# A change to a kernel

A Trainium2 kernel in raw Bass for eight cores. Each change is traced through the code before it is run; then its result is given, and at the end why.

## The inputs

From the reference program:

~~~python
D_MODEL = 1024
BATCH = 8
SEQ = 2048
DEPTH = 1
DEC_BATCH = 128
DEC_SEQ = 4
PAST_LEN = 16384
HEAD_DIM = 64
A_Q_HEADS = 8
A_KV_HEADS = 2
A_GROUP = A_Q_HEADS // A_KV_HEADS
A_WINDOW = 128
B_DIL = ((128, 1), (512, 4), (2048, 16))
B_SLOTS = 4
B_HEADS = B_SLOTS * len(B_DIL)
BLK = 128
ROPE_THETA = 10000.0
D_FF = ((8 * D_MODEL // 3 + 127) // 128) * 128
CONV_W = 3
ALPHA = (2 * DEPTH) ** 0.25
BETA = (8 * DEPTH) ** -0.25
LN_EPS = 1e-5
NEG = -1e30
SCALE = HEAD_DIM ** -0.5
A_Q = A_Q_HEADS * HEAD_DIM
A_KV = A_KV_HEADS * HEAD_DIM
B_W = B_HEADS * HEAD_DIM
N_PROJ = A_Q + 2 * A_KV + 3 * B_W + 2 * D_MODEL
SPLIT_POINTS = (A_Q, A_Q + A_KV, A_Q + 2 * A_KV, A_Q + 2 * A_KV + B_W,
                A_Q + 2 * A_KV + 2 * B_W, A_Q + 2 * A_KV + 3 * B_W,
                A_Q + 2 * A_KV + 3 * B_W + D_MODEL)
def setup_inputs(seed: int = 0) -> dict:
    key = jax.random.key(seed)
    ks = jax.random.split(key, 20)
    def nrm(k, shape, scale=1.0):
        return jax.random.normal(k, shape, jnp.float32) * scale
    la = min(A_WINDOW, PAST_LEN)
    lb1, lb2, lb3 = (min(w, PAST_LEN) for w, _ in B_DIL)
    bo = B_SLOTS * HEAD_DIM
    return {
        'x_prompt': nrm(ks[0], (BATCH, SEQ, D_MODEL)),
        'x_sample': nrm(ks[1], (DEC_BATCH, DEC_SEQ, D_MODEL)),
        'cache_a': nrm(ks[2], (DEPTH, DEC_BATCH, la, 2, A_KV_HEADS, HEAD_DIM)),
        'cache_b1': nrm(ks[3], (DEPTH, DEC_BATCH, lb1, 2, B_SLOTS, HEAD_DIM)),
        'cache_b2': nrm(ks[4], (DEPTH, DEC_BATCH, lb2, 2, B_SLOTS, HEAD_DIM)),
        'cache_b3': nrm(ks[5], (DEPTH, DEC_BATCH, lb3, 2, B_SLOTS, HEAD_DIM)),
        'state_conv': nrm(ks[6], (DEPTH, DEC_BATCH, CONV_W - 1, D_FF)),
        'w_in': nrm(ks[7], (DEPTH, D_MODEL, N_PROJ), D_MODEL ** -0.5),
        'sink_a': nrm(ks[8], (DEPTH, A_Q_HEADS), 0.5),
        'w_br_a': nrm(ks[9], (DEPTH, A_Q, D_MODEL), A_Q ** -0.5),
        'w_br_b': nrm(ks[10], (DEPTH, bo, D_MODEL), bo ** -0.5),
        'w_o': nrm(ks[11], (DEPTH, D_MODEL, D_MODEL), BETA * D_MODEL ** -0.5),
        'ln1_g': 1.0 + nrm(ks[12], (DEPTH, D_MODEL), 0.02),
        'ln1_b': nrm(ks[13], (DEPTH, D_MODEL), 0.02),
        'w_up': nrm(ks[14], (DEPTH, D_MODEL, 2 * D_FF), D_MODEL ** -0.5),
        'conv_w': nrm(ks[15], (DEPTH, CONV_W, D_FF), CONV_W ** -0.5),
        'conv_b': nrm(ks[16], (DEPTH, D_FF), 0.02),
        'w_down': nrm(ks[17], (DEPTH, D_FF, D_MODEL), BETA * D_FF ** -0.5),
        'ln2_g': 1.0 + nrm(ks[18], (DEPTH, D_MODEL), 0.02),
        'ln2_b': nrm(ks[19], (DEPTH, D_MODEL), 0.02),
    }
~~~

## The kernel

This version passes the check below. Parts that the changes do not touch are left out, as marked.

~~~python
from contextlib import ExitStack
import numpy as np
import concourse.bass as bass
import concourse.mybir as mybir
from concourse.bass_utils import run_bass_kernel_spmd
F32 = mybir.dt.float32
BF16 = mybir.dt.bfloat16
AF = mybir.ActivationFunctionType
ALU = mybir.AluOpType
AX = mybir.AxisListType
MUL, ADD = ALU.mult, ALU.add
NCORES = 8
D = 1024
SEQ = 2048
NB = SEQ // 128
NS = 16
TS = 4
NTS = NS * TS
NT = SEQ + NTS
PAST = 16384
DFF = 2816
NJ = DFF // 128
ALPHA = float(2.0 ** 0.25)
SCALE = 0.125
EPS = 1e-5
class Arena:
    def __init__(self, t, nbytes):
        self.t = t
        self.nbytes = nbytes
        self.off = 0
    def at(self, off):
        self.off = off
# ... lines 33 to 89 left out
IN_SPECS = [
# ... lines 91 to 98 left out
OUT_SPECS = [
# ... lines 100 to 106 left out
def build():
    nc = bass.Bass("TRN2", target_bir_lowering=False)
    K = Shared()
    K.nc = nc
    K.I = {n: nc.dram_tensor(n, s, F32, kind="ExternalInput").ap() for n, s in IN_SPECS}
    K.O = {n: nc.dram_tensor(n, s, F32, kind="ExternalOutput").ap() for n, s in OUT_SPECS}
    K.h_scr = nc.dram_tensor("h_scr", [NT, D], F32).ap()
    with ExitStack() as st:
        K.sem = lambda name: st.enter_context(nc.semaphore(name))
        ARENA_BYTES = 206 * 1024
        K.arena_t = st.enter_context(nc.sbuf_tensor("arena", [128, ARENA_BYTES // 2], BF16))
        K.A = Arena(K.arena_t, ARENA_BYTES)
        sb = lambda name, shape, dt: st.enter_context(nc.sbuf_tensor(name, shape, dt))
        K.ident = sb("ident_sb", [128, 128], F32)
        K.idb = sb("idb", [128, 128], BF16)
        PS = st.enter_context(nc.psum_tensor("psum", [128, 4096], F32))
        K.PS = PS
        K.bank = lambda b, n=512, o=0, p0=0, p1=128: PS[p0:p1, b * 512 + o:b * 512 + o + n]
        K.bank_bf = lambda b: PS[:, b * 512:(b + 1) * 512].bitcast(BF16)
        K.o_scr = nc.dram_tensor("o_scr", [3, SEQ, 264], F32).ap()
        K.d_os = [K.sem("d_os%d" % q) for q in range(4)]
# ... lines 128 to 132 left out
        A = K.A
# ... lines 134 to 141 left out
        K.OFF_OBT = (A.off + 63) // 64 * 64
        K.obT = A.alloc([2, NT], BF16)
        K.OFF_P2T = A.off
        K.KA = A.alloc([NS, 128], BF16)
# ... lines 146 to 188 left out
            def _(sp):
                sample[0](sp)
                mixing[0](sp)
            @block.gpsimd
            def _(pool):
                sample[1](pool)
                mixing[1](pool)
            @block.tensor
            def _(pe):
                sample[2](pe)
                mixing[2](pe)
            @block.vector
            def _(dve):
                sample[3](dve)
                mixing[3](dve)
            @block.scalar
            def _(act):
                sample[4](act)
                mixing[4](act)
    return nc
def front(K):
    nc, A, I, O, PS, bank, bank_bf, idb = K.nc, K.A, K.I, K.O, K.PS, K.bank, K.bank_bf, K.idb
    oaT = K.oaT
    NSB = 2
    A.at(0)
    xT = A.alloc([8, NT], BF16)
    WN = A.alloc([8, 1536], BF16)
    WD = [A.alloc([8, 768], BF16) for _ in range(2)]
    QKN = [A.alloc([9, 128], BF16) for _ in range(4)]
# ... lines 218 to 224 left out
    VN = A.alloc([6, 6, 65], BF16)
# ... lines 226 to 232 left out
    P = [A.alloc([1, 1024], BF16) for _ in range(2)]
    PT = [A.alloc([8, 128], BF16) for _ in range(2)]
# ... lines 235 to 237 left out
    MQ = A.alloc([1, 256], BF16)
# ... lines 239 to 245 left out
    def job(kind, i):
# ... lines 247 to 260 left out
        else:
# ... lines 262 to 275 left out
            if dst is not None:
                jb["outs"] = [(dst[:, 0:256], 0, 256), (dst[:, 256:512], 256, 256)]
                jb["out_k"] = [(0, 256, 256, 0)]
                jb["out_v"] = [(1, 0, 256, 256)]
        jobs.append(jb)
        if kind == "N":
            jb["units"] = [("A", i, 0), ("A", i, 1), ("G0", i, 0)]
# ... lines 283 to 297 left out
    NJB = len(jobs)
# ... lines 299 to 302 left out
    LAG = 3
    for j in range(NJB + LAG):
# ... lines 305 to 312 left out
        for q, u in enumerate(us):
            sl[q].update(unit=len(units), moves=True)
            units.append(u)
        for q in ps:
            sl[min(q, n - 1)]["pieces"].append((j, q))
        for q, e in enumerate(rs):
            sl[max(0, n - len(rs) + q)]["extras"].append(e)
        for q, e in enumerate(xs):
            sl[min(q, n - 1)]["extras"].append(e)
        slots.extend(sl)
    NU = len(units)
    slots += [dict(unit=None, moves=True, pieces=[], extras=[], old=[None, None, None]) for _ in range(3)]
    slots.append(dict(unit=None, moves=False, pieces=[], extras=[], old=[None, None, None]))
    line = [None, None, None]
    for q, sl in enumerate(slots):
        if sl["moves"]:
# ... lines 329 to 331 left out
            if k is not None and units[k][0] == "A" and units[k][2] == 1:
                slots[q + 1]["extras"].append(("T", units[k][1], 0))
    GB = [0, 1, 6, 7]
    use, n_use = {}, 0
    def add_use(key):
        use[key] = len(use)
    add_use(("X", 0, 0))
    for sl in slots:
# ... lines 340 to 345 left out
        for e in sl["extras"]:
            add_use(e)
    keys = list(use)
    n_p, n_r, n_v, piece_at, rope_at, v_at = 0, 0, 0, {}, {}, {}
    for j, jb in enumerate(jobs):
# ... lines 351 to 360 left out
    for j, jb in enumerate(jobs):
        rope_done.append(rope_done[-1] + sum(1 for p in jb["pieces"] if p[2]))
    ko_upto, ko_before = [], []
    for j, jb in enumerate(jobs):
        for q in range(len(jb["pieces"])):
            if (j, q) in rope_at:
                ko_upto.append((ko_upto[-1] if ko_upto else 0) + sum(1 for o in jb["out_k"] if o[0] == q))
    ko_before = [0, 0] + ko_upto[:-2]
    outs_j = [j for j, jb in enumerate(jobs) if jb["outs"]]
# ... lines 370 to 403 left out
    def t_done(e, key):
        eng, n = emptied[key]
        e.wait_ge({"VP": v_P, "VO": v_O, "S": a_T}[eng], n)
    def t_free(e, key):
        u = use[key]
        if u >= 4:
            old = keys[u - 4]
            if old[0] == "M":
                if old[1:] in rope_at:
                    e.wait_ge(v_rp, rope_at[old[1:]] + 1)
                if old[1:] in v_at:
                    e.wait_ge(a_v, v_at[old[1:]])
            else:
                t_done(e, old)
    def turned(e, key):
        e.wait_ge(p_T, n_T[key])
    def t_bank(key):
        return bank_bf(GB[use[key] % 4])
    def w_bank(key, n, o=0, p0=0, p1=128):
        return bank(GB[use[key] % 4], n, o, p0, p1)
    def x_src(pos):
        tb = xorder[pos]
        return I["xp"][tb * 128:(tb + 1) * 128, :] if tb < NB else I["xs"][:, :]
    def x_rows(pos):
        return 128 if xorder[pos] < NB else NTS
    def has_prev(k):
        kind, i, _ = units[k]
        return (kind in ("A", "G0") and i > 0) or (kind == "G1" and i >= 4)
    def u_jobs(k):
        kind, i, _ = units[k]
        name = {"A": "N", "G0": "N", "G1": "D4", "G2": "D16"}[kind]
        return [where[(name, i)]] + ([where[(name, i - (4 if kind == "G1" else 1))]] if has_prev(k) else [])
    def qk(k, c, wh):
        kind, i, cp = units[k]
        back = 0 if not wh else (4 if kind == "G1" else 1)
        T = {"A": QKN[(i - back) % 4], "G0": QKN[(i - back) % 4], "G1": QK4[(i - back) % 8], "G2": QK16[i % 4]}[kind]
        if wh is None:
            return T[:, {"A": 2 * cp, "G0": 5, "G1": 0, "G2": 0}[kind] + c, :]
        return T[:, {"A": 4, "G0": 7 + c, "G1": 2 + c, "G2": 2 + c}[kind], :]
    def val(k, c, jh, wh):
        kind, i, cp = units[k]
        if kind == "A":
            return VN[:, (i - wh) % 6, jh, :]
        if kind == "G0":
            return VN[:, (i - wh) % 6, 2 + 2 * c + jh, :]
        if kind == "G1":
            return V4[:, (i - 4 * wh) % 10, 2 * c + jh, :]
        return V16[:, i % 5, 2 * c + jh, :]
    def width(k):
        return 256 if has_prev(k) else 128
    def s_bank(k, jh):
        return 2 + 2 * (k % NSB) + jh
    def scr_rows(k):
        kind, i, _ = units[k]
        if kind == "G0":
            return K.o_scr[0][i * 128:(i + 1) * 128, :]
        if kind == "G1":
            return K.o_scr[1].rearrange("(m p r) c -> m r p c", p=128, r=4)[i // 4, i % 4]
        return K.o_scr[2].rearrange("(p r) c -> r p c", r=16)[i]
    with nc.Block() as block:
        @block.sync
        def _(sp):
            def load_rope(j):
                if j >= 4:
                    sp.wait_ge(v_rp, rope_done[j - 3])
                sp.dma_start(out=rope[j % 4][:, 0, :], in_=I["rope"][:, jobs[j]["ti"], :, :].rearrange("p a b -> p (a b)")).then_inc(d_rp[j % 4], 16)
# ... lines 470 to 492 left out
            def load_x(pos):
                if pos >= 2:
                    turned(pool, ("X", pos - 2, 0))
                pool.dma_start(out=xbf[pos % 2][0:x_rows(pos), 0, :], in_=x_src(pos)).then_inc(d_x[pos % 2], 16)
            def load_w(q):
                if q < 3:
                    pool.dma_start(out=WN[:, :, q * 512:(q + 1) * 512], in_=I["wN"].rearrange("(kc p) n -> p kc n", p=128)[:, :, q * 512:(q + 1) * 512]).then_inc(d_W[q], 16)
                else:
                    pool.dma_start(out=WD[q - 3][:, :, :], in_=I["wD"].rearrange("(kc p) n -> p kc n", p=128)[:, :, (q - 3) * 768:(q - 2) * 768]).then_inc(d_W[q], 16)
            def load_key(dst, i, sem):
                src = I["cb2"] if i < NS else I["cb3"]
                pool.dma_start(out=dst[:, :, :], in_=src[i % NS].rearrange("(m r) c -> m r c", r=(4 if i < NS else 16))[:, 0:4, 0:256]).then_inc(sem, 16)
# ... lines 505 to 568 left out
            def turn_x(pos):
                key, n = ("X", pos, 0), x_rows(pos)
                pe.wait_ge(d_x[pos % 2], 16 * (pos // 2 + 1))
                t_free(pe, key)
                for kc in range(8):
                    ins = pe.transpose(t_bank(key)[:, kc * 128:kc * 128 + n], xbf[pos % 2][0:n, 0, kc * 128:(kc + 1) * 128], idb[0:n, 0:n])
                ins.then_inc(p_T, 1)
            def turn_r(j, q):
                jb, key = jobs[j], ("R", j, q)
                n, (c0, nch) = jb["n"], jb["R"][q]
                pe.wait_ge(o_rb, rope_done[j + 1])
                t_free(pe, key)
                for h in range(nch):
                    ins = pe.transpose(t_bank(key)[:, h * 128:h * 128 + n], Rb[j % 2][0:n, 0, (c0 + h) * 128:(c0 + h + 1) * 128], idb[0:n, 0:n])
                ins.then_inc(p_T, 1)
            def turn_o(b):
                key = ("T", b, 0)
                pe.wait_ge(o_on, 2 * b + 2)
                t_free(pe, key)
                for c in range(4):
                    ins = pe.transpose(t_bank(key)[:, c * 128:(c + 1) * 128], On[b % 2][:, c, :], idb[:, :])
                ins.then_inc(p_T, 1)
            def piece(j, q):
                jb, key = jobs[j], ("M", j, q)
                n, (c0, nn, nr) = jb["n"], jb["pieces"][q]
                t_done(pe, ("X", xorder.index(jb["xn"]), 0))
                pe.wait_ge(d_W[jb["dW"][q]], 16)
                t_free(pe, key)
                for kc in range(8):
                    ins = pe.matmul(w_bank(key, nn, 0, 0, n), jb["x"](kc), jb["W"][:, kc, c0:c0 + nn], start=(kc == 0), stop=(kc == 7))
                ins.then_inc(p_m, 1)
# ... lines 600 to 617 left out
            def turn_p(k):
                key, w = ("P", k, 0), width(k)
                pe.wait_ge(a_ex, k + 1)
                t_free(pe, key)
                for s in range(4 * w // 128):
                    ins = pe.transpose(t_bank(key)[:, s * 128:(s + 1) * 128], P[k % 2][:, 0, s * 128:(s + 1) * 128], idb[:, :])
                ins.then_inc(p_T, 1)
            def values(k):
                key, nw = ("O", k, 0), width(k) // 128
                t_done(pe, ("P", k, 0))
                for j in u_jobs(k):
                    pe.wait_ge(a_v, v_at[(j, len(jobs[j]["pieces"]) - 1)])
                t_free(pe, key)
                for c in range(2):
                    for jh in range(2):
                        for wh in range(nw):
                            ins = pe.matmul(w_bank(key, 65, (2 * c + jh) * 65), PT[k % 2][:, (jh * 2 + c) * nw + wh, :], val(k, c, jh, wh),
                                            start=(wh == 0), stop=(wh == nw - 1))
                ins.then_inc(p_T, 1)
# ... lines 637 to 655 left out
        def _(dve):
            def largest(k):
                w = width(k)
                S = PS[:, s_bank(k, 0) * 512:s_bank(k, 0) * 512 + 1024].rearrange("p (j x) -> p j x", j=2)[:, :, 0:2 * w].rearrange("p j (c s) -> p j c s", c=2)
                dve.wait_ge(p_S, k + 1)
                if k >= 1:
                    dve.wait_ge(v_nm, k)
                dve.tensor_reduce(out=mx[:, 0, :].rearrange("p (j c) -> p j c", j=2), in_=S, axis=AX.X, op=ALU.max, negate=True).then_inc(v_mx, 1)
# ... lines 664 to 677 left out
            def empty_p(k):
                key, ns = ("P", k, 0), 4 * width(k) // 128
                turned(dve, key)
                dve.tensor_copy(out=PT[k % 2][:, 0:ns, :], in_=t_bank(key).rearrange("p (a b) -> p a b", b=128)[:, 0:ns, :]).then_inc(v_P, 1)
# ... lines 682 to 699 left out
            def empty_o(k):
                key = ("O", k, 0)
                turned(dve, key)
                dve.tensor_copy(out=Os[n_b[k] % 4][:, 0, 0:260], in_=w_bank(key, 260)).then_inc(v_O, 1)
            def denominator(k):
                x = n_a[k]
                t_done(dve, ("O", k, 0))
                dve.wait_ge(a_es, x + 1)
                if x >= 2:
                    dve.wait_ge(o_on, x - 1)
                dve.tensor_tensor(out=dn[x % 2][:, 0, :].rearrange("p (c j) -> p c j", c=2), in0=Ao[x % 2][:, 0, :].rearrange("p (c j d) -> p c j d", c=2, d=65)[:, :, :, 64],
                                  in1=es[x % 2][:, 0, :].rearrange("p (j c) -> p c j", j=2), op=ADD).then_inc(v_dn, 1)
            def invert(k):
                x = n_a[k]
                dve.wait_ge(v_dn, 2 * x + 1)
                dve.reciprocal(out=dn[x % 2][:, 0, :], in_=dn[x % 2][:, 0, :]).then_inc(v_dn, 1)
# ... lines 716 to 737 left out
            def empty_x(pos):
                key = ("X", pos, 0)
                turned(act, key)
                act.copy(out=xT[:, 0:8, xorder[pos] * 128:xorder[pos] * 128 + x_rows(pos)],
                         in_=t_bank(key).rearrange("p (a b) -> p a b", b=128)[:, :, 0:x_rows(pos)]).then_inc(a_T, 1)
# ... lines 743 to 758 left out
            def empty_o(k):
                x = n_a[k]
                turned(act, ("O", k, 0))
                if x >= 2:
                    act.wait_ge(o_on, x - 1)
                act.copy(out=Ao[x % 2][:, 0, :], in_=w_bank(("O", k, 0), 260)).then_inc(a_T, 1)
# ... lines 765 to 780 left out
            def empty_r(j, q):
                jb, key = jobs[j], ("R", j, q)
                c0, nch = jb["R"][q]
                turned(act, key)
                act.copy(out=jb["T"][:, c0:c0 + nch, :], in_=t_bank(key).rearrange("p (a b) -> p a b", b=128)[:, 0:nch, 0:jb["n"]]).then_inc(a_T, 1)
# ... lines 786 to 793 left out
                        copy_v(j, q)
                for kind, a, q in sl["extras"]:
                    if kind == "X":
                        empty_x(a)
                    elif kind == "R":
                        empty_r(a, q)
                    else:
                        turned(act, ("T", a, 0))
                        act.copy(out=oaT[:, 0:4, a * 128:(a + 1) * 128], in_=t_bank(("T", a, 0)).rearrange("p (a b) -> p a b", b=128)[:, 0:4, :]).then_inc(a_T, 1)
def attn_sample(K):
    nc, A, I, bank, bank_bf, PS = K.nc, K.A, K.I, K.bank, K.bank_bf, K.PS
    idb, QS, VS, oaT, obT = K.idb, K.QS, K.VS, K.oaT, K.obT
    KR, NX1 = K.KR, K.NX1
    Kx, smb, sinkr = K.Kx, K.smb, K.sinkr
    KA, K0, Kd = K.KA, K.K0, K.Kd
    A.at(K.OFF_P2T + K.KEYS_BYTES)
    Qsp = A.alloc([10, NS, 32], BF16)
    Qd = A.alloc([10, 128], BF16)
    Pb = A.alloc([2, 1344], BF16)
    Pa = A.alloc([4, 192], F32)
    Pab = A.alloc([4, 192], BF16)
    nsink = A.alloc([1, 4], F32)
    nmA = A.alloc([1, 4], F32)
    esA = A.alloc([1, 4], F32)
    deA = A.alloc([1, 4], F32)
    nmB = A.alloc([1, 2], F32)
    deB = A.alloc([1, 2], F32)
    ob = [A.alloc([2, 256], BF16) for _ in range(2)]
    gm = [A.alloc([2, 4], F32) for _ in range(2)]
    ge = [A.alloc([6, 4], F32) for _ in range(2)]
    gw = [A.alloc([6, 4], F32) for _ in range(2)]
    gd = A.alloc([2, 4], F32)
    assert A.off <= K.OFF_V
    A.at(K.OFF_XT_END)
    Om = [A.alloc([6, 264], F32) for _ in range(2)]
    Sb = A.alloc([2, 1344], F32)
    assert A.off <= 57 * 1024
    VA, V0, Vd, PTa, PTb, VR = K.VA, K.V0, K.Vd, K.PTa, K.PTb, K.VR
    MD, MC, MN = smb[:, 0, 0:512], smb[:, 0, 512:704], smb[:, 0, 704:768]
    qch = [0, 1, 2, 3, 5, 6, 9, 10, 13, 14]
    kch = [4, 4, 4, 4, 7, 8, 11, 12, 15, 16]
    uses = [("A", list(range(0, 8))), ("A", list(range(8, 16)))] + [("g0", list(range(q, q + 4))) for q in range(0, NS, 4)]
    uses += [("g1", [n]) for n in range(NS)] + [("g2", [n]) for n in range(NS)]
    U_A, U_0, U_1, U_2 = 2, 6, 22, 38
    order, emptied, use, n_e = [], [], {}, {"V": 0, "S": 0}
    for u in range(U_2):
        order.append(("K", u))
        if u >= 8 and u % 4 == 0:
            order.append(("M", (u - 8) // 4))
    for key in order:
        eng = "V" if key[0] == "M" or key[1] % 2 == 0 else "S"
        n_e[eng] += 1
        use[key] = len(emptied)
        emptied.append((eng, n_e[eng]))
    NT_ = len(order)
    s_new = lambda pc: {4: bank(4, 64, 256), 5: bank(4, 64, 320), 6: bank(4, 64, 384), 7: bank(4, 64, 448),
                        8: bank(3, 64, 384), 9: bank(3, 64, 448)}[pc]
    s_A = lambda pc, n=192, o=0: bank(2 + pc // 2, n, (pc % 2) * 192 + o)
    d_bank = {("g1", 0): 0, ("g1", 1): 1, ("g2", 0): 5, ("g2", 1): 2}
    def key_place(i):
        return Kx[i] if i < NX1 else Kd[(i - NX1) % KR]
    def spread(pc):
        base = Qsp[:, pc, 0:4, 0:8]
        return bass.AP(tensor=base.tensor, offset=base.offset, ap=[base.ap[0], [32, 4], [136, 4], [1, 8]])
    d_om = [K.sem("d_om%d" % q) for q in range(2)]
    v_gm, v_gs, a_gx, v_g, o_g, v_ob = K.sem("s_vgm"), K.sem("s_vgs"), K.sem("s_agx"), K.sem("s_vg"), K.sem("s_og"), K.sem("s_vob")
    d_m = K.d_m
    d_ka, d_k0, d_kd = K.d_ka, K.d_k0, K.d_kd
    d_va, d_vd = K.d_va, K.d_vd
    o_qz, v_qz, o_qs, a_qs, v_qs = K.sem("o_qz"), K.sem("v_qz"), K.sem("o_qs"), K.sem("a_qs"), K.sem("v_qs")
    p_kt, v_kt, a_kt, p_sc, p_new = K.sem("p_kt"), K.sem("v_kt"), K.sem("a_kt"), K.sem("p_sc"), K.sem("p_new")
    v_nA, a_eA, v_pA = K.sem("v_nA"), K.sem("a_eA"), K.sem("v_pA")
    v_sb, a_sb, v_nB, a_eB, v_rB, v_pB, a_pB = K.sem("v_sb"), K.sem("a_sb"), K.sem("v_nB"), K.sem("a_eB"), K.sem("v_rB"), K.sem("v_pB"), K.sem("a_pB")
    p_pt, v_pt, a_pt = K.sem("p_pt"), K.sem("v_pt"), K.sem("a_pt")
    K.p_pt, K.v_pt, K.a_pt, K.p_sc, K.U_2, K.v_pB, K.a_pB, K.v_ob = p_pt, v_pt, a_pt, p_sc, U_2, v_pB, a_pB, v_ob
    def sync(sp):
        for q in range(4):
            sp.wait_ge(K.d_os[q], 16 * 12)
        for m in range(NB // 2):
            if m >= 2:
                sp.wait_ge(v_ob, 2 * (m - 1))
            for i in range(2):
                b = 2 * m + i
                sp.dma_start(out=Om[m % 2][:, 3 * i:3 * i + 3, :], in_=K.o_scr.rearrange("g n x -> n g x")[b * 128:(b + 1) * 128, :, :]).then_inc(d_om[m % 2], 16)
    def gpsimd(pool):
        pool.memset(Qd[:, :, :], 0.0).then_inc(o_qz, 1)
        pool.wait_ge(o_qz, 1)
        for pc in range(10):
            pool.tensor_copy(out=Qd[0:64, pc, :].rearrange("p (g k j t) -> p g k j t", k=4, j=2, t=4)[:, :, :, 0, :],
                             in_=QS[0:64, qch[pc], :].rearrange("p (k g t) -> p g k t", g=4, t=4)).then_inc(o_qs, 1)
        for ab in range(2):
            pool.dma_start(out=K.Wg0[:, :, ab * 512:(ab + 1) * 512],
                           in_=I["wg"].rearrange("(kc p) n -> p kc n", p=128)[:, :, ab * 1024:ab * 1024 + 512]).then_inc(K.d_wg[0], 16)
        pool.dma_start(out=K.Wbra[:, :, :], in_=I["wbra"].rearrange("(kc p) n -> p kc n", p=128)).then_inc(K.d_wbr, 16)
        pool.dma_start(out=K.Wbrb[:, :, :], in_=I["wbrb"].rearrange("(kc p) n -> p kc n", p=128)).then_inc(K.d_wbr, 16)
        def load_k(i):
            pool.wait_ge(p_sc, U_0 + i - KR + 1)
            src = I["cb2"] if i < NS else I["cb3"]
            pool.dma_start(out=Kd[(i - NX1) % KR][:, :, :],
                           in_=src[i % NS].rearrange("(m r) c -> m r c", r=(4 if i < NS else 16))[:, 0:4, 0:256]).then_inc(d_kd[(i - NX1) % KR], 16)
        def merge(m):
            o = Om[m % 2]
            oh = o[:, :, 0:260].rearrange("p x (h d) -> p x h d", d=65)
            pool.wait_ge(v_g, 4 * m + 4)
            pool.tensor_tensor(out=oh[:, :, :, 0:64], in0=oh[:, :, :, 0:64], in1=gw[m % 2][:, :, :].unsqueeze(3).to_broadcast([128, 6, 4, 64]), op=MUL).then_inc(o_g, 1)
# ... lines 899 to 912 left out
    def tensor(pe):
        def k_loaded(u):
            g, ns = uses[u]
            if g == "A":
                pe.wait_ge(d_ka, 16)
            elif g == "g0":
                pe.wait_ge(d_k0, 16)
            else:
                i = ns[0] + (NS if g == "g2" else 0)
                if i < NX1:
                    pe.wait_ge(K.d_kx, 16 * NX1)
                else:
                    pe.wait_ge(d_kd[(i - NX1) % KR], 16 * ((i - NX1) // KR + 1))
        def turned(x):
            eng, n = emptied[x]
            pe.wait_ge(v_kt if eng == "V" else a_kt, n)
        def turn(u):
            g, ns = uses[u]
            x = use[("K", u)]
            k_loaded(u)
            if x >= 2:
                turned(x - 2)
            tb = bank_bf(6 + x % 2)
            for s in range(8):
                if g == "A":
                    src = KA[:, ns[s], :]
                elif g == "g0":
                    src = K0[:, ns[s // 2], (s % 2) * 128:(s % 2) * 128 + 128]
                else:
                    i = ns[0] + (NS if g == "g2" else 0)
                    src = key_place(i)[:, s // 2, (s % 2) * 128:(s % 2) * 128 + 128]
                ins = pe.transpose(tb[:, s * 128:(s + 1) * 128], src, idb[:, :])
            ins.then_inc(p_kt, 1)
        def turn_m(m):
            x = use[("M", m)]
            pe.wait_ge(v_ob, 2 * m + 2)
            turned(x - 2)
            for c in range(2):
                for i in range(2):
                    ins = pe.transpose(bank_bf(6 + x % 2)[:, (2 * c + i) * 128:(2 * c + i + 1) * 128], ob[m % 2][:, i, c * 128:(c + 1) * 128], idb[:, :])
            ins.then_inc(p_kt, 1)
        def score(u):
            g, ns = uses[u]
            turned(use[("K", u)])
            if u == 0:
                for h in range(2):
                    pe.matmul(bank(2 + h, 384), idb[:, :], MC.unsqueeze(1).to_broadcast([128, 2, 192]), start=True, stop=True)
            if u == U_A:
                pe.matmul(bank(4, 256), idb[:, :], MC[:, 0:128].unsqueeze(1).to_broadcast([128, 2, 128]), start=True, stop=True)
            if u == U_0 or u == U_1:
                if u == U_1:
                    pe.wait_ge(a_eA, 4)
                for c in range(2):
                    pe.matmul(bank(d_bank[(g, c)]), idb[:, :], MD, start=True, stop=True)
            for n in ns:
                g_, p0 = n % 4, (n % 4) * 32
                if g == "A":
                    for pc in range(4):
                        ins = pe.matmul(s_A(pc, 128)[p0:p0 + 32, :], Qsp[:, pc, n, :], KA[:, n, :],
                                        start=False, stop=True, skip_group_check=True)
                elif g == "g0":
                    for c in range(2):
                        ins = pe.matmul(bank(4, 128, c * 128, p0, p0 + 32), Qsp[:, 4 + c, n, :], K0[:, n, c * 128:(c + 1) * 128],
                                        start=False, stop=True, skip_group_check=True)
                else:
                    i, pc = (n, 6) if g == "g1" else (n + NS, 8)
                    for c in range(2):
                        ins = pe.matmul(bank(d_bank[(g, c)], 512, 0, p0, p0 + 32), Qsp[:, pc + c, n, :], key_place(i)[:, :, c * 128:(c + 1) * 128],
                                        start=False, stop=True, skip_group_check=True)
            ins.then_inc(p_sc, 1)
        turn(0)
        turn(1)
        pe.wait_ge(d_m, 32)
        pe.wait_ge(o_qs, 10)
        pe.wait_ge(a_qs, 10)
        pe.wait_ge(v_qs, 10)
        for pc in range(4, 10):
            pe.matmul(s_new(pc), idb[:, :], MC[:, 128:192] if pc < 6 else MN, start=True, stop=True)
            ins = pe.matmul(s_new(pc), Qd[:, pc, :],
                            QS[:, kch[pc], :], start=False, stop=True, skip_group_check=True)
        ins.then_inc(p_new, 1)
        score(0)
        for pc in range(4):
            ins = pe.matmul(s_A(pc, 64, 128), Qd[:, pc, :], QS[:, kch[pc], :], start=False, stop=True, skip_group_check=True)
        ins.then_inc(p_new, 1)
        for u in range(2, U_2):
            turn(u)
            score(u - 1)
            if u >= 8 and u % 4 == 0:
                turn_m((u - 8) // 4)
        score(U_2 - 1)
        pe.wait_ge(v_pA, 1)
        turned(NT_ - 2)
        for pc in range(4):
            pe.transpose(bank_bf(6)[:, pc * 256:pc * 256 + 128], Pab[:, pc, 0:128], idb[:, :])
            ins = pe.transpose(bank_bf(6)[0:64, pc * 256 + 128:pc * 256 + 256], Pab[:, pc, 128:192], idb[:, :])
        ins.then_inc(p_pt, 1)
        slots = [(c, s) for c in range(2) for s in range(12)]
        for q in range(3):
            if q == 0:
                pe.wait_ge(v_pB, 1)
                turned(NT_ - 1)
            if q == 1:
                pe.wait_ge(a_pB, 1)
                pe.wait_ge(v_pt, 1)
            if q == 2:
                pe.wait_ge(a_pt, 1)
            tb = bank_bf(7 - q % 2)
            for x, (c, s) in enumerate(slots[q * 8:(q + 1) * 8]):
                if s < 9:
                    ins = pe.transpose(tb[:, x * 128:(x + 1) * 128], Pb[:, c, s * 128:(s + 1) * 128], idb[:, :])
                else:
                    ins = pe.transpose(tb[0:64, x * 128:(x + 1) * 128], Pb[:, c, 1152 + (s - 9) * 64:1152 + (s - 8) * 64], idb[:, :])
            ins.then_inc(p_pt, 1)
    def turn_place(u):
        g, ns = uses[u]
        tb = bank_bf(6 + use[("K", u)] % 2)
        if g == "A":
            dst = KA[:, ns[0]:ns[0] + 8, :]
        elif g == "g0":
            dst = K0[:, ns[0]:ns[0] + 4, :]
        else:
            dst = key_place(ns[0] + (NS if g == "g2" else 0))[:, :, :]
        return dst, tb.rearrange("p (a b) -> p a b", b=dst.shape[2])
    def vector(dve):
        dve.wait_ge(d_m, 32)
        dve.tensor_scalar(out=nsink[:, 0, :], in0=sinkr[:, 0, :], scalar1=-1.0, scalar2=None, op0=MUL).then_inc(v_nA, 1)
        def group_weights(m):
            x = m % 2
            nm = Om[x][:, :, 260:264]
            dve.wait_ge(d_om[x], 32 * (m // 2 + 1))
            if m >= 2:
                dve.wait_ge(v_g, 4 * (m - 2) + 4)
            dve.tensor_reduce(out=gm[x][:, :, :], in_=nm.rearrange("p (b g) h -> p b h g", g=3), axis=AX.X, op=ALU.min).then_inc(v_gm, 1)
            dve.wait_ge(v_gm, m + 1)
            dve.tensor_tensor(out=ge[x][:, :, :].rearrange("p (b g) h -> p b g h", g=3), in0=gm[x][:, :, :].unsqueeze(2).to_broadcast([128, 2, 3, 4]),
                              in1=nm.rearrange("p (b g) h -> p b g h", g=3), op=ALU.subtract).then_inc(v_gs, 1)
        def group_sum(m):
            x = m % 2
            den = Om[x][:, :, 0:260].rearrange("p x (h d) -> p x h d", d=65)[:, :, :, 64]
            dve.wait_ge(a_gx, m + 1)
            if m >= 2:
                dve.wait_ge(o_g, m - 1)
            dve.tensor_tensor(out=gw[x][:, :, :], in0=ge[x][:, :, :], in1=den, op=MUL).then_inc(v_g, 1)
            dve.wait_ge(v_g, 4 * m + 1)
            dve.tensor_reduce(out=gd[:, :, :], in_=gw[x][:, :, :].rearrange("p (b g) h -> p b h g", g=3), axis=AX.X, op=ADD).then_inc(v_g, 1)
            dve.wait_ge(v_g, 4 * m + 2)
            dve.reciprocal(out=gd[:, :, :], in_=gd[:, :, :]).then_inc(v_g, 1)
            dve.wait_ge(v_g, 4 * m + 3)
            dve.tensor_tensor(out=gw[x][:, :, :].rearrange("p (b g) h -> p b g h", g=3), in0=ge[x][:, :, :].rearrange("p (b g) h -> p b g h", g=3),
                              in1=gd[:, :, :].unsqueeze(2).to_broadcast([128, 2, 3, 4]), op=MUL).then_inc(v_g, 1)
        def group_add(m):
            ob_ = Om[m % 2][:, :, 0:260].rearrange("p (b g) (h d) -> p b g h d", g=3, d=65)
            dve.wait_ge(o_g, m + 1)
            dve.tensor_tensor(out=ob_[:, :, 0, :, 0:64], in0=ob_[:, :, 0, :, 0:64], in1=ob_[:, :, 1, :, 0:64], op=ADD).then_inc(v_ob, 1)
            dve.wait_ge(v_ob, 2 * m + 1)
            if m >= 2:
                dve.wait_ge(p_kt, use[("M", m - 2)] + 1)
            dve.tensor_tensor(out=ob[m % 2][:, :, :].rearrange("p b (h d) -> p b h d", d=64), in0=ob_[:, :, 0, :, 0:64], in1=ob_[:, :, 2, :, 0:64], op=ADD).then_inc(v_ob, 1)
        dve.memset(Qsp[:, :, :, :], 0.0).then_inc(v_qz, 1)
        dve.wait_ge(v_qz, 1)
        for pc in range(10):
            dve.wait_ge(o_qs, pc + 1)
            dve.wait_ge(a_qs, pc + 1)
            dve.tensor_copy(out=spread(pc), in_=Qd[:, pc, :].rearrange("p (g k x) -> p g k x", k=4, x=8)).then_inc(v_qs, 1)
        for u in range(0, U_2, 2):
            dst, src = turn_place(u)
            dve.wait_ge(p_kt, use[("K", u)] + 1)
            dve.tensor_copy(out=dst, in_=src).then_inc(v_kt, 1)
            if u >= 8 and u % 4 == 0:
                m = (u - 8) // 4
                x = use[("M", m)]
                dve.wait_ge(p_kt, x + 1)
                dve.tensor_copy(out=obT[:, 0:2, m * 256:(m + 1) * 256], in_=bank_bf(6 + x % 2).rearrange("p (a b) -> p a b", b=256)[:, 0:2, :]).then_inc(v_kt, 1)
            if u % 4 == 0 and u // 4 < NB // 2:
                group_weights(u // 4)
            if u % 4 == 2 and (u - 2) // 4 < NB // 2:
                group_sum((u - 2) // 4)
            if u % 4 == 2 and 0 <= (u - 6) // 4 < NB // 2:
                group_add((u - 6) // 4)
            if u == U_A:
                dve.wait_ge(p_sc, U_A)
                dve.wait_ge(p_new, 2)
                for h in range(2):
                    ins = dve.tensor_reduce(out=nmA[:, 0, 2 * h:2 * h + 2], in_=bank(2 + h, 384).rearrange("p (a b) -> p a b", b=192), axis=AX.X, op=ALU.max, negate=True)
                ins.then_inc(v_nA, 1)
                dve.wait_ge(v_nA, 2)
                dve.scalar_tensor_tensor(out=nmA[:, 0, :], in0=nmA[:, 0, :], scalar=SCALE, in1=nsink[:, 0, :], op0=MUL, op1=ALU.min).then_inc(v_nA, 1)
                dve.wait_ge(v_nA, 3)
                dve.tensor_tensor(out=esA[:, 0, :], in0=sinkr[:, 0, :], in1=nmA[:, 0, :], op=ADD).then_inc(v_nA, 1)
            if u == U_0:
                dve.wait_ge(p_sc, U_0)
                dve.wait_ge(p_new, 1)
                dve.tensor_copy(out=Sb[:, :, 0:128], in_=bank(4, 256).rearrange("p (c x) -> p c x", c=2))
                dve.tensor_copy(out=Sb[:, :, 1152:1280].rearrange("p c (g x) -> p c g x", g=2), in_=bank(4, 256, 256).rearrange("p (g c x) -> p c g x", g=2, c=2)).then_inc(v_sb, 1)
                dve.wait_ge(a_eA, 5)
                dve.tensor_tensor(out=deA[:, 0, :], in0=deA[:, 0, :], in1=esA[:, 0, :], op=ADD).then_inc(v_nA, 1)
                dve.wait_ge(v_nA, 5)
                dve.reciprocal(out=deA[:, 0, :], in_=deA[:, 0, :]).then_inc(v_nA, 1)
                dve.wait_ge(v_nA, 6)
                dve.tensor_tensor(out=Pab[:, :, :], in0=Pa[:, :, :], in1=deA[:, 0, :].unsqueeze(2).to_broadcast([128, 4, 192]), op=MUL).then_inc(v_pA, 1)
            if u == U_1:
                dve.wait_ge(p_sc, U_1)
                dve.tensor_copy(out=Sb[:, 0, 128:640], in_=bank(0)).then_inc(v_sb, 1)
        dve.wait_ge(p_sc, U_2)
        dve.tensor_copy(out=Sb[:, 0, 640:1152], in_=bank(5)).then_inc(v_sb, 1)
        dve.wait_ge(a_sb, 3)
        dve.wait_ge(v_sb, 3)
        for c in range(2):
            dve.tensor_reduce(out=nmB[:, 0, c:c + 1], in_=Sb[:, c, :], axis=AX.X, op=ALU.max, negate=True).then_inc(v_nB, 1)
            dve.wait_ge(v_nB, 2 * c + 1)
            dve.tensor_scalar(out=nmB[:, 0, c:c + 1], in0=nmB[:, 0, c:c + 1], scalar1=SCALE, scalar2=None, op0=MUL).then_inc(v_nB, 1)
        for c in range(2):
            dve.wait_ge(a_eB, c + 1)
            dve.reciprocal(out=deB[:, 0, c:c + 1], in_=deB[:, 0, c:c + 1]).then_inc(v_rB, 1)
            if c == 0:
                dve.wait_ge(v_rB, 1)
                dve.tensor_scalar(out=Pb[:, 0, :], in0=Sb[:, 0, :], scalar1=deB[:, 0, 0:1], scalar2=None, op0=MUL).then_inc(v_pB, 1)
        dve.wait_ge(p_pt, 1)
        dve.tensor_copy(out=PTa[:, :, :], in_=bank_bf(6).rearrange("p (a b) -> p a b", b=128)).then_inc(v_pt, 1)
        dve.wait_ge(p_pt, 3)
        dve.tensor_copy(out=PTb[:, 8:16, :], in_=bank_bf(6).rearrange("p (a b) -> p a b", b=128)).then_inc(v_pt, 1)
    def scalar(act):
        act.wait_ge(o_qz, 1)
        for pc in range(10):
            act.copy(out=Qd[64:128, pc, :].rearrange("p (g k j t) -> p g k j t", k=4, j=2, t=4)[:, :, :, 1, :],
                     in_=QS[64:128, qch[pc], :].rearrange("p (k g t) -> p g k t", g=4, t=4)).then_inc(a_qs, 1)
        for u in range(1, U_2, 2):
            dst, src = turn_place(u)
            act.wait_ge(p_kt, use[("K", u)] + 1)
            act.copy(out=dst, in_=src).then_inc(a_kt, 1)
            if u % 4 == 1 and u // 4 < NB // 2:
                m = u // 4
                act.wait_ge(v_gs, m + 1)
                act.activation(out=ge[m % 2][:, :, :], in_=ge[m % 2][:, :, :], func=AF.Exp).then_inc(a_gx, 1)
            if u == U_A + 1:
                act.wait_ge(v_nA, 4)
                for pc in range(4):
                    act.activation(out=Pa[:, pc, :], in_=s_A(pc), func=AF.Exp, scale=SCALE, bias=nmA[:, 0, pc:pc + 1], accum_out=deA[:, 0, pc:pc + 1]).then_inc(a_eA, 1)
                act.activation(out=esA[:, 0, :], in_=esA[:, 0, :], func=AF.Exp).then_inc(a_eA, 1)
                act.wait_ge(p_new, 1)
                act.copy(out=Sb[:, :, 1280:1344], in_=bank(3, 128, 384).rearrange("p (c x) -> p c x", c=2)).then_inc(a_sb, 1)
            if u == U_1 + 1:
                act.wait_ge(p_sc, U_1)
                act.copy(out=Sb[:, 1, 128:640], in_=bank(1)).then_inc(a_sb, 1)
        act.wait_ge(p_sc, U_2)
        act.copy(out=Sb[:, 1, 640:1152], in_=bank(2)).then_inc(a_sb, 1)
        for c in range(2):
            act.wait_ge(v_nB, 2 * c + 2)
            act.activation(out=Sb[:, c, :], in_=Sb[:, c, :], func=AF.Exp, scale=SCALE, bias=nmB[:, 0, c:c + 1], accum_out=deB[:, 0, c:c + 1]).then_inc(a_eB, 1)
        act.wait_ge(v_rB, 2)
        act.activation(out=Pb[:, 1, :], in_=Sb[:, 1, :], func=AF.Copy, scale=deB[:, 0, 1:2]).then_inc(a_pB, 1)
        act.wait_ge(p_pt, 2)
        act.copy(out=PTb[:, 0:8, :], in_=bank_bf(7).rearrange("p (a b) -> p a b", b=128)).then_inc(a_pt, 1)
        act.wait_ge(p_pt, 4)
        act.copy(out=PTb[:, 16:24, :], in_=bank_bf(7).rearrange("p (a b) -> p a b", b=128)).then_inc(a_pt, 1)
    return sync, gpsimd, tensor, vector, scalar
def mix_ffn(K):
    nc, A, I, O, bank, bank_bf, idb, ident = K.nc, K.A, K.I, K.O, K.bank, K.bank_bf, K.idb, K.ident
    oaT, obT, h_scr, tiles = K.oaT, K.obT, K.h_scr, K.tiles
    A.at(0)
    xT = A.alloc([8, NT], BF16)
# ... lines 1175 to 1182 left out
    NX = 4
# ... lines 1184 to 1221 left out
    NH = 4
# ... lines 1223 to 1233 left out
    NP = SEQ - 1696
    NUT = len(upt)
    NC = NJ * NUT
    quads = [list(range(q, min(q + 4, NJ))) for q in range(0, NJ, 4)]
    NQ = len(quads)
    v4 = lambda ap: ap.rearrange("p (n t) -> p n t", t=4)
    subs = []
    for ti, (t0, TT_) in enumerate(tiles):
        for sbk in range((TT_ + 127) // 128):
            subs.append((ti, t0 + sbk * 128, min(128, TT_ - sbk * 128)))
    NSUB, NTI = len(subs), len(tiles)
    slots = []
    for ti in range(NTI + 1):
        for f in range(8):
            sl = dict(gate=(ti, f) if ti < NTI else None, out=None, norm=None, turn=None, values=None)
            olds = [q for q, sq in enumerate(subs) if sq[0] == ti - 1]
            if f // 2 < len(olds):
                sl["out"] = (olds[f // 2], f % 2)
            slots.append(sl)
    for s in range(len(slots) - 2):
        if slots[s]["out"] is not None and slots[s]["out"][1] == 1:
            slots[s + 1]["norm"] = slots[s + 2]["turn"] = slots[s]["out"][0]
    V_SLOT = 1
    for n in range(-1, NS):
        slots[V_SLOT + 1 + n]["values"] = n
    PB = [0, 2, 6, 4]
    keys, emptied, n_e = [], {}, {"S": 0, "V": 0}
    for sl in slots:
        if sl["gate"] is not None:
            keys += [sl["gate"] + (w,) for w in ("ga", "gb", "ra", "rb")]
    use = {key: u for u, key in enumerate(keys)}
    for key in keys:
        eng = "V" if key[-1] in ("ra", "rb") else "S"
# ... lines 1267 to 1269 left out
    TAIL = 8 * NTI
# ... lines 1271 to 1290 left out
    def filled(e, key):
        e.wait_ge(p_w, use[key] + 1)
    def left(e, key):
        eng, n = emptied[key]
        e.wait_ge(a_w if eng == "S" else v_w, n)
    def free(e, key):
        if use[key] >= 4:
            left(e, keys[use[key] - 4])
    def wb(key, n):
        return bank(use[key] % 4, n)
    def xrows(t0, n):
        return I["xp"][t0:t0 + n, :] if t0 < SEQ else I["xs"][t0 - SEQ:t0 - SEQ + n, :]
    def mix_done(e):
        e.wait_ge(v_h, NSUB)
        for q in range(NX):
            e.wait_ge(d_z[q], 16 * len(range(q, NSUB, NX)))
# ... lines 1307 to 1329 left out
        def load_z(i):
            _, s0, n = subs[i]
            if i >= NH:
                sp.wait_ge(v_z5, 2 * (i - NH + 1))
            sp.wait_ge(d_z[i % NX], 16 * (i // NX + 1))
            sp.dma_start(out=hb5[i % NH][0:n, 0, :], in_=h_scr[s0:s0 + n, :]).then_inc(d_hb[i % NH], 16)
# ... lines 1336 to 1364 left out
        def load_w(j):
            if j >= 3:
                pool.wait_ge(p_up, 2 * NUT * (j - 2))
            pool.dma_start(out=wu[j % 3][:, :, 0:128], in_=wupv[:, :, j * 128:(j + 1) * 128]).then_inc(d_wu[j % 3], 16)
            pool.dma_start(out=wu[j % 3][:, :, 128:256], in_=wupv[:, :, DFF + j * 128:DFF + (j + 1) * 128]).then_inc(d_wu[j % 3], 16)
        def load_v(n):
            for gi, (src, r_) in enumerate(((I["cb2"], 4), (I["cb3"], 16))):
                pool.dma_start(out=Vd[n % VR][:, gi, :, :], in_=src[n].rearrange("(m r) c -> m r c", r=r_)[:, 0:4, 256:512]).then_inc(d_vd[n % VR], 16)
        def affine(q):
            n = subs[q][2]
            rows = xs[q % NX][0:n, 0, :].rearrange("p (c x) -> p c x", c=4)
            pool.wait_ge(a_hn, 2 * q + 2)
            pool.tensor_tensor(out=rows, in0=rows, in1=ln_g[0:n, :, :], op=MUL).then_inc(o_h, 1)
            pool.wait_ge(o_h, 3 * q + 1)
            for hf in range(2):
                pool.tensor_tensor(out=rows[:, 2 * hf:2 * hf + 2, :], in0=rows[:, 2 * hf:2 * hf + 2, :], in1=ln_b[hf][0:n, :, :], op=ADD).then_inc(o_h, 1)
# ... lines 1381 to 1426 left out
    def tensor(pe):
        def gate(ti, f):
# ... lines 1429 to 1450 left out
            for c in range(2):
                ins = pe.matmul(wb(key, n), Wbrb[:, c, f * 128:(f + 1) * 128], obT[:, c, t0:t0 + n], start=(c == 0), stop=(c == 1))
            ins.then_inc(p_w, 1)
        def out(q, hf):
            ti, s0, n = subs[q]
            c0 = s0 - tiles[ti][0]
            if q == 0 and hf == 0:
                pe.wait_ge(d_wo, 16)
            pe.wait_ge(o_m, 8 * (ti + 1))
            if 2 * q + hf >= 1:
                pe.wait_ge(v_z, 2 * q + hf)
            for kc in range(8):
                ins = pe.matmul(bank(4, 512, 0, 0, n), mT[ti % 2][:, kc, c0:c0 + n], Wo[:, kc, hf * 512:(hf + 1) * 512],
                                start=(kc == 0), stop=(kc == 7))
            ins.then_inc(p_mix, 1)
        def turn_h(q):
            n = subs[q][2]
            pe.wait_ge(a_hn, 2 * q + 1)
            if q >= 1:
                pe.wait_ge(v_h, q)
            for kc in range(8):
                ins = pe.transpose(bank_bf(5)[:, kc * 128:kc * 128 + n], hb3[q % 2][0:n, 0, kc * 128:(kc + 1) * 128], idb[0:n, 0:n])
            ins.then_inc(p_h, 1)
        def values(n):
# ... lines 1475 to 1495 left out
        def turn_state():
            pe.wait_ge(d_cv, 48)
            for q, js in enumerate(quads):
                if q < 2:
                    pe.wait_ge(v_h, NSUB)
                else:
                    pe.wait_ge(a_st, q - 1)
                for j in js:
                    ins = pe.transpose(bank(4 + q % 2, 32, (j - js[0]) * 32), stc_in[0:32, 0, j * 128:(j + 1) * 128], ident[0:32, 0:32])
                ins.then_inc(p_st, 1)
# ... lines 1506 to 1529 left out
        def down(i):
            _, s0, n = subs[i]
            b0 = PB[i % 4]
            if i < 4:
                pe.wait_ge(a_a0, last_use[i] + 1)
                pe.wait_ge(v_gm, last_use[i] + 1)
            else:
                pe.wait_ge(v_z5, 2 * (i - 3))
            for hf in range(2):
                for j in range(NJ):
                    ins = pe.matmul(bank(b0 + hf, 512, 0, 0, n), gT[:, j, s0:s0 + n], Wd[:, j, hf * 512:(hf + 1) * 512], start=(j == 0), stop=(j == NJ - 1))
                ins.then_inc(p_dn, 1)
# ... lines 1542 to 1576 left out
        def sigmoid(ti, f):
            g, n = gate_no[(ti, f)], tiles[ti][1]
            for ab, w in enumerate(("ga", "gb")):
                key = (ti, f, w)
                filled(act, key)
                if g >= 2:
                    act.wait_ge(o_m, g - 1)
                act.activation(out=sg[2 * (g % 2) + ab][:, 0, 0:n], in_=wb(key, n), func=AF.Sigmoid).then_inc(a_w, 1)
        def normalise(q):
            n, zx = subs[q][2], xs[q % NX]
            act.wait_ge(v_st, 2 * q + 2)
            act.activation(out=rs[0:n, q, 0:1], in_=st3[q % 2][0:n, 0, 13:14], func=AF.Sqrt, bias=EPS).then_inc(a_sq, 1)
            act.wait_ge(v_rs, 2 * q + 2)
            if q >= 2:
                act.wait_ge(p_h, q - 1)
            act.activation(out=hb3[q % 2][0:n, 0, :], in_=zx[0:n, 0, :], func=AF.Identity, scale=rs[0:n, q, 0:1], bias=rs[0:n, q, 1:2]).then_inc(a_hn, 1)
            act.activation(out=zx[0:n, 0, :], in_=zx[0:n, 0, :], func=AF.Identity, scale=rs[0:n, q, 0:1], bias=rs[0:n, q, 1:2]).then_inc(a_hn, 1)
        def gelu(c):
            n = upt[c % NUT][1]
            act.wait_ge(v_cv, 2 * (c + 1))
            act.activation(out=a0[c % 4][:, 0, 0:n], in_=a0[c % 4][:, 0, 0:n], func=AF.Gelu).then_inc(a_ge, 1)
# ... lines 1598 to 1646 left out
    def vector(dve):
        def apply(ti, f):
            g, n = gate_no[(ti, f)], tiles[ti][1]
            for ab, (w, wg) in enumerate((("ra", "ga"), ("rb", "gb"))):
                key, t_ = (ti, f, w), sg[2 * (g % 2) + ab][:, 0, 0:n]
                filled(dve, key)
                left(dve, (ti, f, wg))
                dve.tensor_tensor(out=t_, in0=wb(key, n), in1=t_, op=MUL).then_inc(v_w, 1)
        def residual(q, hf):
            n, zx = subs[q][2], xs[q % NX]
            if hf == 0:
                dve.wait_ge(d_xs[q % NX], 16 * (q // NX + 1))
            dve.wait_ge(p_mix, 2 * q + hf + 1)
            dve.scalar_tensor_tensor(out=zx[0:n, 0, hf * 512:(hf + 1) * 512], in0=zx[0:n, 0, hf * 512:(hf + 1) * 512], scalar=ALPHA,
                                     in1=bank(4, 512, 0, 0, n), op0=MUL, op1=ADD).then_inc(v_z, 1)
        def statistics(q):
            n, st_, zx = subs[q][2], st3[q % 2], xs[q % NX]
            dve.wait_ge(v_z, 2 * q + 2)
            if q >= 2:
                dve.wait_ge(a_sq, q - 1)
                dve.wait_ge(v_rs, 2 * (q - 1))
            dve.bn_stats(out=st_[0:n, 0, 0:6], in_=zx[0:n, 0, 0:512])
            dve.bn_stats(out=st_[0:n, 0, 6:12], in_=zx[0:n, 0, 512:1024]).then_inc(v_st, 1)
            dve.wait_ge(v_st, 2 * q + 1)
            dve.bn_aggr(out=st_[0:n, 0, 12:14], in_=st_[0:n, 0, 0:12]).then_inc(v_st, 1)
        def invert(q):
            n, st_ = subs[q][2], st3[q % 2]
            dve.wait_ge(a_sq, q + 1)
            dve.reciprocal(out=rs[0:n, q, 0:1], in_=rs[0:n, q, 0:1]).then_inc(v_rs, 1)
            dve.wait_ge(v_rs, 2 * q + 1)
            dve.wait_ge(v_st, 2 * q + 2)
            dve.tensor_scalar(out=rs[0:n, q, 1:2], in0=st_[0:n, 0, 12:13], scalar1=-1.0, scalar2=rs[0:n, q, 0:1], op0=MUL, op1=MUL).then_inc(v_rs, 1)
        def place_h(q):
            _, s0, n = subs[q]
            dve.wait_ge(p_h, q + 1)
            for kc in range(8):
                ins = dve.tensor_scalar(out=hT[:, kc, s0:s0 + n], in0=bank_bf(5)[:, kc * 128:kc * 128 + n], scalar1=gcol[:, 0, kc:kc + 1],
                                        scalar2=gcol[:, 1, kc:kc + 1], op0=MUL, op1=ADD)
            ins.then_inc(v_h, 1)
        dve.wait_ge(d_gc, 16)
        for s, sl in enumerate(slots):
# ... lines 1688 to 1697 left out
            if s >= 1 and slots[s - 1]["values"] == NS - 1:
                dve.wait_ge(p_pv, NS + 1)
                for c in range(2):
                    for j in range(2):
                        ins = dve.tensor_copy(out=obT[j * 64:j * 64 + 64, c, SEQ:SEQ + NTS].rearrange("p (k g t) -> p g k t", g=4, t=4),
                                              in_=bank(7, 128, c * 128, j * 64, j * 64 + 64).rearrange("p (g k j t) -> p g k j t", k=4, j=2, t=4)[:, :, :, j, :])
                ins.then_inc(v_oe, 1)
        dve.wait_ge(d_cv, 48)
        def gate(c):
            j, (t0, TT_) = c // NUT, upt[c % NUT]
            dve.wait_ge(p_up, 2 * c + 2)
            dve.wait_ge(a_ge, c + 1)
            dve.tensor_tensor(out=gT[:, j, t0:t0 + TT_], in0=bank(PB[c % 4] + 1, TT_), in1=a0[c % 4][:, 0, 0:TT_], op=MUL).then_inc(v_gm, 1)
# ... lines 1711 to 1759 left out
_CACHE = {}
def kernel(x_prompt, x_sample, cache_a, cache_b1, cache_b2, cache_b3, state_conv,
# ... lines 1762 to 1773 left out
    for c in range(NCORES):
        n0, n1 = c * NS, (c + 1) * NS
        m = dict(shared)
        m.update(xp=xp[c], xs=xs[n0:n1].reshape(NTS, D),
                 ca=ca[n0:n1].reshape(NS, 128, 256), cb1=cb1[n0:n1].reshape(NS, 128, 512),
                 cb2=cb2[n0:n1].reshape(NS, 512, 512), cb3=cb3[n0:n1].reshape(NS, 2048, 512),
                 stc=stc[n0:n1].reshape(NS * 2, DFF))
        in_maps.append({k: np.ascontiguousarray(m[k]) for k, _ in IN_SPECS})
    if "nc" not in _CACHE:
        _CACHE["nc"] = build()
    res = run_bass_kernel_spmd(_CACHE["nc"], in_maps, core_ids=list(range(NCORES)))
    R = res.results
# ... lines 1786 to 1796 left out
~~~

## The check

Each version is built for the chip and then run in the instruction-level simulator with its race detector on. The run must end, and the outputs must be finite and agree with the reference within bounds. A version can fail by a data race, a semaphore race, a deadlock, NaN or inf, wrong values, a read of memory that it has not written, or a refusal by the build. The simulator fills memory that was never written with NaN and refuses most reads of bytes that still belong to an earlier tile.

## Change 1, to the kernel above

~~~diff
--- before.py
+++ after.py
@@ -838,8 +838,9 @@
     order, emptied, use, n_e = [], [], {}, {"V": 0, "S": 0}
     for u in range(U_2):
         order.append(("K", u))
-        if u >= 8 and u % 4 == 0:
-            order.append(("M", (u - 8) // 4))
+        if u >= 10 and u % 4 == 2:
+            order.append(("M", (u - 10) // 4))
+    order.append(("M", 7))
     for key in order:
         eng = "V" if key[0] == "M" or key[1] % 2 == 0 else "S"
         n_e[eng] += 1
@@ -998,8 +999,9 @@
         for u in range(2, U_2):
             turn(u)
             score(u - 1)
-            if u >= 8 and u % 4 == 0:
-                turn_m((u - 8) // 4)
+            if u >= 10 and u % 4 == 2:
+                turn_m((u - 10) // 4)
+        turn_m(7)
         score(U_2 - 1)
         pe.wait_ge(v_pA, 1)
         turned(NT_ - 2)
@@ -1069,6 +1071,10 @@
             if m >= 2:
                 dve.wait_ge(p_kt, use[("M", m - 2)] + 1)
             dve.tensor_tensor(out=ob[m % 2][:, :, :].rearrange("p b (h d) -> p b h d", d=64), in0=ob_[:, :, 0, :, 0:64], in1=ob_[:, :, 2, :, 0:64], op=ADD).then_inc(v_ob, 1)
+        def empty_m(m):
+            x = use[("M", m)]
+            dve.wait_ge(p_kt, x + 1)
+            dve.tensor_copy(out=obT[:, 0:2, m * 256:(m + 1) * 256], in_=bank_bf(6 + x % 2).rearrange("p (a b) -> p a b", b=256)[:, 0:2, :]).then_inc(v_kt, 1)
         dve.memset(Qsp[:, :, :, :], 0.0).then_inc(v_qz, 1)
         dve.wait_ge(v_qz, 1)
         for pc in range(10):
@@ -1079,11 +1085,8 @@
             dst, src = turn_place(u)
             dve.wait_ge(p_kt, use[("K", u)] + 1)
             dve.tensor_copy(out=dst, in_=src).then_inc(v_kt, 1)
-            if u >= 8 and u % 4 == 0:
-                m = (u - 8) // 4
-                x = use[("M", m)]
-                dve.wait_ge(p_kt, x + 1)
-                dve.tensor_copy(out=obT[:, 0:2, m * 256:(m + 1) * 256], in_=bank_bf(6 + x % 2).rearrange("p (a b) -> p a b", b=256)[:, 0:2, :]).then_inc(v_kt, 1)
+            if u >= 10 and u % 4 == 2:
+                empty_m((u - 10) // 4)
             if u % 4 == 0 and u // 4 < NB // 2:
                 group_weights(u // 4)
             if u % 4 == 2 and (u - 2) // 4 < NB // 2:
~~~

### Trace

1. The diff, hunk by hunk.
 - Hunk 1 (`order`): M(m) now follows K(10+4m) instead of K(8+4m), inside the loop; `("M", 7)` is appended after the loop. It alters `use`, `emptied` and `NT_`, so also the bank parity `6 + x % 2` and the counts on `v_kt`/`a_kt`.
 - Hunk 2 (`tensor`): `turn_m` moves to u = 10, 14, ...; `turn_m(7)` is called after the loop, before `score(U_2 - 1)`. It touches banks 6/7, `ob`, `p_kt`, `v_ob`.
 - Hunk 3 (`vector`): a new helper `empty_m(m)` copies bank 6/7 to `obT` and increments `v_kt`.
 - Hunk 4 (`vector` loop): the old inline copy goes; `empty_m((u - 10) // 4)` is called for u >= 10 with u % 4 == 2.

2. The new numbering from hunk 1. U_2 = 38. K0..K10 take 0..10, M0 takes 11, K11..K14 take 12..15, M1 takes 16. In general M(m) takes 11+5m for m = 0..6, so M6 = 41, just after K34 = 40. Then K35 = 42, K36 = 43, K37 = 44, M7 = 45. `NT_` is 46, as before. The last two entries have swapped: formerly M7 = 44 and K37 = 45, now K37 = 44 (bank 6) and M7 = 45 (bank 7).
 The counts in `emptied`: the V side holds 19 even K keys and 8 M keys, 27 in all; the S side holds 19 odd K keys. K36 is V number 19+7 = 26, and M7 is V number 27. K37 is S number 19.

3. Does PE issue its turns in the order of `order`? First trips: turn(0), turn(1), then `turn(u)`, `score(u - 1)`, and at u = 10 `turn_m(0)`. That gives K10, M0, K11, which agrees. Middle trip: at u = 22, K22 then M3 = 26, and K22 = 25. Last: u = 34 gives K34, M6; then K35, K36, K37, and after the loop M7. Each closes with one `p_kt` increment, so `p_kt` reaches x+1 at each key. The order agrees throughout.

4. Can PE stall in its loop on the moved M turns? `turn_m(0)` needs `v_ob` >= 2; `group_add(0)` runs on DVE at u = 6, before DVE needs K10. `turn_m(6)` at u = 34 needs `v_ob` >= 14, supplied by `group_add(6)` at u = 30. `turn_m(7)` needs 16, supplied by `group_add(7)` at u = 34. Each M turn also asks `turned(x - 2)`: for M0 that is x = 9, K9, on ACT; for M7 it is x = 43, K36, needing `v_kt` >= 26. With 19 K copies and 7 M copies by DVE, 26 is reached at u = 36. So these waits are met.

5. Does `group_add`'s reuse of `ob[m % 2]` still hold? It waits `p_kt >= use[("M", m - 2)] + 1`. For m = 2 it runs at u = 14 and needs `p_kt` >= 12, which M0's turn at PE u = 10 gives. For m = 7, at u = 34, it needs M5 = 36, so 37, given at PE u = 30. The wait follows the new numbers through `use`, and PE's completion increment on the last transpose covers the read of `ob`. No overwrite, no stall.

6. DVE's own order against the V counts. Through u = 10 it copies K0, K2, K4, K6, K8, K10, which is `v_kt` = 6, and then `empty_m(0)` makes 7. The list gives M0 the count 7, and PE's turn(12), x = 13, asks `turned(11)`, hence `v_kt` >= 7. At u = 14 the counts are K12 = 8, K14 = 9, M1 = 10; these agree with the list K12, K14, M1. Operands of `empty_m` are those of the removed copy: PSUM read as bf16, written to SBUF bf16 `obT`, legal for VectorE by the Trainium skill's page "PSUM — Partial Sum Buffer", which allows VectorE PSUM reads of any aligned dtype.

7. Which M keys does DVE empty? The call is `if u >= 10 and u % 4 == 2: empty_m((u - 10) // 4)` inside `for u in range(0, U_2, 2)`. The values of u are 10, 14, 18, 22, 26, 30, 34, so m = 0..6. The next would be 38, outside the range, whose last u is 36. Hunks 1 and 2 both add an explicit m = 7 after their loops. Does the vector code add one as well? Hunk 4 ends inside the loop and no later hunk exists; after the loop the text goes from the `u == U_1` block directly to `dve.wait_ge(p_sc, U_2)`, then the `Sb` copy. `empty_m` is local to `vector(dve)`, so left-out code elsewhere cannot call it. M7 is turned into bank 7 and never copied out.

8. Who waits for the missing increment? DVE's `v_kt` ends at 19 + 7 = 26. After scoring, PE runs `turned(NT_ - 2)`: entry 44, K37, S number 19; ACT copies K37 at u = 37, so `a_kt` = 19 and the Pab transposes into bank 6 proceed, raising `p_pt` to 1. Then in q == 0, `pe.wait_ge(v_pB, 1)` is met by DVE's `Pb[:, 0, :]`, and `turned(NT_ - 1)`: entry 45, M7, V number 27, becomes `pe.wait_ge(v_kt, 27)`. Nothing raises it past 26.

9. Can any engine free PE from there? DVE takes `p_pt` >= 1, copies `PTa`, then waits `p_pt` >= 3. ACT finishes `Pb[:, 1, :]` and waits `p_pt` >= 2. Only PE raises `p_pt`, and PE is held. The order is the same on every schedule, since each engine's queue is in program order at the waits.

10. Could something else fail sooner? Bank 6: K37 read by ACT before Pab's transposes, ordered by `a_kt` >= 19. Bank 7: M7's transposes follow K36's copy through `v_kt` >= 26. `obT` columns 1792..2047 stay unwritten, but a reader of them on PE lies past the stuck wait. Parts of `gpsimd` and the mixing `sync` are left out and are not judged; printed `v_ob` increments are unchanged in number at 16.

11. Weighing: the order list and PE include M7 while DVE omits it, so PE's wait for `v_kt` 27 stays at 26. This is certain and comes before any use of the unwritten `obT` columns. The forecast is a deadlock at the first Pb transpose group.

Verdict before the run: it deadlocks (chance of passing: 2 in 100).

### Result

The version deadlocked.

~~~text
DeadlockException: Deadlock detected!
simulate(): machine quiescent with 5 timeline(s) still parked — deadlock:
  Core 0: PE is stuck at I-9664 (EventSemaphore, just before kernel.py:1025): v_kt (Sem179) is 26 and must be >= 27. Everything found on this core that adds to it has run; DVE I-14714 (TensorCopy, kernel.py:1087) is the last in program order.
  Core 0: DVE is stuck at I-14733 (EventSemaphore, just before kernel.py:1137): p_pt (Sem193) is 1 and must be >= 3. PE I-9672 (Matmult, kernel.py:1025) would add 1, but comes 8 instructions after I-9664, where PE is stuck; 2 more instructions would add to it.
  Core 0: ACT is stuck at I-16858 (EventSemaphore, just before kernel.py:1169): p_pt (Sem193) is 1 and must be >= 2. PE I-9672 (Matmult, kernel.py:1025) would add 1, but comes 8 instructions after I-9664, where PE is stuck; 2 more instructions would add to it.
  Core 0: SP is stuck at I-8024 (EventSemaphore, just before kernel.py:1312): p_pt (Sem193) is 1 and must be >= 4. PE I-9672 (Matmult, kernel.py:1025) would add 1, but comes 8 instructions after I-9664, where PE is stuck; 2 more instructions would add to it.
  Core 0: PL is stuck at I-8276 (EventSemaphore, just before kernel.py:1395): m_vw (Sem208) is 0 and must be >= 2. DVE I-14738 (TensorTensor, kernel.py:1657) would add 1, but comes 5 instructions after I-14733, where DVE is stuck; 79 more instructions would add to it.
~~~

## Trying a fix

Steps 7 and 8 found it: kernel.py:1025 is `turned(NT_ - 1)`, where PE needs `v_kt` 27 for M7 and DVE stops at 26. The repair must supply DVE's copy of M7 after its loop, matching `order` and PE; lowering the wait would leave `obT` columns unwritten.

~~~diff
--- before.py
+++ after.py
@@ -1118,4 +1118,5 @@
                 dve.wait_ge(p_sc, U_1)
                 dve.tensor_copy(out=Sb[:, 0, 128:640], in_=bank(0)).then_inc(v_sb, 1)
+        empty_m(7)
         dve.wait_ge(p_sc, U_2)
         dve.tensor_copy(out=Sb[:, 0, 640:1152], in_=bank(5)).then_inc(v_sb, 1)
~~~

DVE then empties M7 after K36, so `v_kt` reaches 27 and `obT` columns 1792 to 2047 are filled. Its wait for `p_kt` 46 needs only K36's copy, K37's turn and `v_ob` 16, all earlier than this point, so no cycle forms. Bank 7 stays guarded until the copy ends, and no space is added. The remaining risk is a reuse of `ob` or `obT` in left-out lines, which seems small because M7's turn still precedes the last `p_sc` increment. Chance of passing: 94 in 100.

The patched version passed the check.

The run confirms that the one added line clears the deadlock and that the check finds nothing behind it; it was not run on a chip. The patch cures the fault, keeps the whole change and adds only the missing copy with its own wait. One statement of the try is false: line 1025 is the transpose that begins `ins = pe.transpose(tb[:, x * 128`, and `turned(NT_ - 1)` stands at line 1016.

## Why change 1 failed

The rule comes from the code: a wait on a count that no instruction reaches never ends. Before the change, M0 to M7 fell at u = 8, 12, ..., 36, inside the loops of the list, of PE and of DVE alike, so the three agreed without a peeled trip. A chip would hang too; the Trainium skill's page "Debugging Trainium Hangs" lists unsatisfiable semaphore waits as a cause (not run).

The trace in hindsight. The forecast was right, and steps 7 and 8 decided it. The recounted numbers of steps 2 and 8 hold: K37 = 44, M7 = 45, `NT_` = 46, K36 as V number 26 and K37 as S number 19. Step 1 is wrong about `NT_`: hunk 1 does not alter it, and it is 46 before and after, as step 2 says. Hunk 1 also leaves each odd K key's own count on `a_kt` as it was, since it moves only M keys, which count on `v_kt`. The forecast rests on neither point. The result bears out step 9: DVE, ACT and PE are parked as described. Step 10 left parts of `gpsimd` and the mixing `sync` unjudged; the message puts SP and Pool behind the same stall, and the check finds nothing further in the patched version. The `obT` columns that step 10 calls unwritten are written there by `empty_m(7)`.

To carry over. When a turn moves later in a loop and its last trip is peeled off past the end, check that the numbering, the producer and the emptying copy each still make that trip, in the loop or after it and in the same order, and compare the final semaphore count with the largest wait.
